# A change to a kernel

A Trainium2 kernel in Tile for eight cores. Each change is traced through the code before it is run; then its result is given, and at the end why.

## The inputs

From the reference program:

~~~python
D_MODEL = 2048
BATCH = 1
SEQ = 256
DEPTH = 2
N_MIXERS = 2
N_A_LAYERS = (DEPTH + 1) // 2
N_B_LAYERS = DEPTH // 2
DA_HEAD_DIM = 128
DA_HEADS = D_MODEL // (2 * DA_HEAD_DIM)
SW_HEAD_DIM = 64
SW_HEADS = D_MODEL // SW_HEAD_DIM
SW_KV_HEADS = SW_HEADS // 8
SW_GROUP = SW_HEADS // SW_KV_HEADS
SW_QKV_WIDTH = (SW_HEADS + 2 * SW_KV_HEADS) * SW_HEAD_DIM
WINDOW = 128
Q_BLOCK = 128
D_FF = 4 * D_MODEL
ROPE_THETA = 10000.0
LN_EPS = 1e-5
ALPHA = (2 * DEPTH) ** 0.25
BETA = (8 * DEPTH) ** -0.25
N_MOD = 6
kernel_name = "hybrid_diffattn_swa_sink_deepnorm_adaln"
_drawn_inputs = setup_float32
def setup_float32(seed: int = 0) -> dict:
    key = jax.random.key(0)
    ks = jax.random.split(key, 24)
    f32 = jnp.float32
    def nrm(k, shape, s):
        return jax.random.normal(k, shape, f32) * s
    D = D_MODEL
    return {
        "x": nrm(ks[0], (BATCH, SEQ, D), 1.0),
        "c": nrm(ks[1], (BATCH, D), 1.0),
        "w_ada": nrm(ks[2], (DEPTH, D, N_MOD * D), 0.2 * D ** -0.5),
        "b_ada": nrm(ks[3], (DEPTH, N_MOD * D), 0.02),
        "ln_mix_g": 1.0 + nrm(ks[4], (DEPTH, D), 0.02),
        "ln_mix_b": nrm(ks[5], (DEPTH, D), 0.02),
        "ln_mlp_g": 1.0 + nrm(ks[6], (DEPTH, D), 0.02),
        "ln_mlp_b": nrm(ks[7], (DEPTH, D), 0.02),
        "w_up": nrm(ks[8], (DEPTH, D, D_FF), D ** -0.5),
        "w_down": nrm(ks[9], (DEPTH, D_FF, D), BETA * D_FF ** -0.5),
        "a_w_qkv": nrm(ks[10], (N_A_LAYERS, D, 3 * D), D ** -0.5),
        "a_w_o": nrm(ks[11], (N_A_LAYERS, D, D), BETA * D ** -0.5),
        "a_lambda_q1": nrm(ks[12], (N_A_LAYERS, DA_HEAD_DIM), 0.1),
        "a_lambda_k1": nrm(ks[13], (N_A_LAYERS, DA_HEAD_DIM), 0.1),
        "a_lambda_q2": nrm(ks[14], (N_A_LAYERS, DA_HEAD_DIM), 0.1),
        "a_lambda_k2": nrm(ks[15], (N_A_LAYERS, DA_HEAD_DIM), 0.1),
        "a_subln_g": 1.0 + nrm(ks[16], (N_A_LAYERS, 2 * DA_HEAD_DIM), 0.02),
        "b_w_qkv": nrm(ks[17], (N_B_LAYERS, D, SW_QKV_WIDTH), D ** -0.5),
        "b_b_qkv": nrm(ks[18], (N_B_LAYERS, SW_QKV_WIDTH), 0.02),
        "b_sinks": nrm(ks[19], (N_B_LAYERS, SW_HEADS), 0.5),
        "b_w_o": nrm(ks[20], (N_B_LAYERS, D, D), BETA * D ** -0.5),
        "b_b_o": nrm(ks[21], (N_B_LAYERS, D), 0.02),
    }
def setup_float32(seed=0):
    import zlib
    import numpy as np
    out = dict(_drawn_inputs(seed))
    spreads = {}
    factors = {'a_lambda_q2': 3.091,
     'a_lambda_k2': 3.1,
     'a_subln_g': 22.42,
     'b_b_qkv': 7.227,
     'b_sinks': 8.0,
     'b_b_o': 3.819}
    for name, (base, spread) in spreads.items():
        noise = np.random.default_rng([zlib.crc32(name.encode()), seed]).standard_normal(out[name].shape)
        drawn = base * np.exp(spread * noise) if base else spread * noise
        out[name] = __import__('jax').numpy.asarray(drawn.astype(out[name].dtype))
    for name, factor in factors.items():
        out[name] = (out[name] * factor).astype(out[name].dtype)
    return out
def setup_inputs():
    return {k: jnp.asarray(v).astype(jnp.bfloat16) for k, v in setup_float32(0).items()}
~~~

## The kernel

This version passes the check below. Parts that the changes do not touch are left out, as marked.

~~~python
import math
import numpy as np
import ml_dtypes
from concourse import mybir, bass
F32 = mybir.dt.float32
BF = mybir.dt.bfloat16
ALU = mybir.AluOpType
ACT = mybir.ActivationFunctionType
AX = mybir.AxisListType.X
EPS = 1e-5
ALPHA = 4.0 ** 0.25
D = 2048
NEG = -1e30
GROUPS = [list(range(8))]
E8 = ("core_a", "core_b", "hbm")
def input_shard_spec():
    col3 = (None, None, E8)
    return {
        "w_up": col3,
        "w_down": (None, E8, None),
        "a_w_o": col3,
        "b_w_o": col3,
        "ln_mix_g": (None, E8),
        "ln_mix_b": (None, E8),
        "b_b_o": (None, E8),
        "b_sinks": (None, E8),
    }
def _tables():
    t = np.arange(256, dtype=np.float64)
    def rope(dim):
        inv = 1.0 / (10000.0 ** (np.arange(0, dim, 2, dtype=np.float64) / dim))
        ang = inv[:, None] * t[None, :]
        c, s = np.cos(ang), np.sin(ang)
        return np.concatenate([c, c], 0), np.concatenate([-s, s], 0)
    ca, sa = rope(128)
    cb, sb = rope(64)
    cb, sb = np.tile(cb, (2, 1)), np.tile(sb, (2, 1))
# ... lines 38 to 56 left out
def kernel(tc, ins, outs):
# ... lines 58 to 61 left out
    NA, NB = 1024, 1920
    NSEM = 40
    SYNC = mybir.DependencyInfo(mybir.DependencyClass.Sync, mybir.DependencyReason.DATA)
# ... lines 65 to 77 left out
    ):
        crow = cp.tile([16, 128], BF, name="crow")
        nc.scalar.dma_start(out=crow[:], in_=ins["c"][0].rearrange("(k p) -> k p", p=128))
        cst = cp.tile([128, NB], BF, name="cst")
        csu = cp.tile([128, 256], BF, name="csu")
        nc.scalar.dma_start(out=cst[:, 0:128], in_=table[:, 0:128])
        rowa = cp.tile([12, 256], BF, name="rowa")
        nc.scalar.dma_start(out=rowa[:], in_=ins["b_ada"][:, :].rearrange("l (s n) -> (l s) n", s=6)[:, bass.ds(ap_ * 256, 256)])
        nc.scalar.preload_act_table(ACT.Silu)
        xo = cp.tile([128, 2, 256], BF, name="xo")
        nc.sync.dma_start(out=xo[:], in_=x_in[0][:, bass.ds(sp * 256, 256)].rearrange("(h p) d -> p h d", p=128))
        rowb = cp.tile([8, 256], BF, name="rowb")
        rowc = cp.tile([6, 256], BF, name="rowc")
        nc.vector.memset(rowc[:], 0.0)
        row8 = cp.tile([8, 2, 256], BF, name="row8")
        sink = cp.tile([128, 4], BF, name="sink")
        bq = ins["b_b_qkv"][0]
        def small_loads_b():
            for n, nm in enumerate(("a_lambda_q1", "a_lambda_k1", "a_lambda_q2", "a_lambda_k2")):
                nc.gpsimd.dma_start(out=rowb[n // 2:1 + n // 2, 128 * (n % 2):128 * (n % 2) + 128], in_=ins[nm][:, :])
            nc.gpsimd.dma_start(out=rowb[2:3, :], in_=ins["a_subln_g"][:, :])
            for n, nm in enumerate(("ln_mix_g", "ln_mix_b")):
                nc.gpsimd.dma_start(out=rowb[3 + 2 * n:5 + 2 * n, :], in_=ins[nm][:, :])
            nc.gpsimd.dma_start(out=rowb[7:8, :], in_=ins["b_b_o"][:, :])
        def small_loads_c():
            gp = nc.gpsimd.partition_id()
            for n, nm in enumerate(("ln_mlp_g", "ln_mlp_b")):
                nc.gpsimd.dma_start(out=rowc[2 * n:2 + 2 * n, :], in_=ins[nm][:, bass.ds(gp * 256, 256)])
                nc.gpsimd.dma_start(out=row8[:, n, :], in_=ins[nm][1].rearrange("(c n) -> c n", c=8))
            nc.gpsimd.dma_start(out=rowc[4:5, :], in_=bq[bass.ds(gp * 256, 256)].unsqueeze(0))
            nc.gpsimd.dma_start(out=rowc[5:6, 0:64], in_=bq[bass.ds((gp // 2) * 64 + 2048, 64)].unsqueeze(0))
            nc.gpsimd.dma_start(out=rowc[5:6, 64:128], in_=bq[bass.ds((gp // 2) * 64 + 2304, 64)].unsqueeze(0))
            nc.gpsimd.dma_start(out=sink[:], in_=ins["b_sinks"][0].partition_broadcast(128))
        queue = []
        units = {}
        def throttled(i):
            if len(queue) >= 3:
                tc.add_manual_dep(i.ins, queue[-3].ins.name, SYNC, reason="throttle")
            queue.append(i)
        W = {}
        def load(srcs, shape, key):
            t = wp.tile([128, 4096], BF, name="wt", tag="w")
            v = t[:].rearrange("p (a b) -> p a b", b=shape)
            half = 2048 // shape
            for a0 in range(2):
                for n, (s, c0, c1) in enumerate(srcs):
                    sl = slice(a0 * half, a0 * half + half)
                    i = nc.sync.dma_start(out=v[:, sl, c0:c1], in_=s[:, sl, :])
                    throttled(i)
                    if n == 0:
                        units[key + (a0,)] = i
            W[key] = v
        def kview(w):
            return w.rearrange("(k p) n -> p k n", p=128)
        def load_ada(l, s):
            v = kview(ins["w_ada"][l])
            load([(v[:, :, bass.ds(sp * 256 + 2048 * s, 256)], 0, 256)], 256, ("ada", l, s))
# ... lines 135 to 138 left out
        def load_mlp_up(l):
            v = kview(ins["w_up"][l])
            for n in range(4):
                load([(v[:, :, 256 * n:256 * n + 256], 0, 256)], 256, ("up", l, n))
        def load_mlp_down(l):
            v = kview(ins["w_down"][l])
            for n in range(4):
                load([(v[:, :, 512 * n:512 * n + 512], 0, 512)], 512, ("dn", l, n))
# ... lines 147 to 181 left out
        warm = cp.tile([128, 4], F32, name="warm")
        nc.vector.memset(warm[:], 0.0)
        ones = cp.tile([128, 128], BF, name="ones")
        nc.vector.memset(ones[:], 1.0)
        onesd = cp.tile([128, 2], BF, name="onesd")
        nc.vector.memset(onesd[:], 1.0 / D)
        epst = cp.tile([128, 1], F32, name="epst")
        nc.vector.memset(epst[:], EPS)
        pc = px.tile([128, 1024], BF, name="pc", tag="ax")
        nc.tensor.transpose(pc[:, 0:16], crow[:], ident[0:16, 0:16])
        cact = cp.tile([128, 16], BF, name="cact")
        nc.scalar.activation(cact[:], pc[:, 0:16], ACT.Silu)
        nc.scalar.preload_act_table_set("natural_log_exp_and_others")
        xT = cp.tile([128, 2, 2, 128], BF, name="xT")
        p = pm.tile([128, 2, 2, 128], BF, name="ptx", tag="mm")
# ... lines 197 to 200 left out
        pt = px.tile([128, 1024], BF, name="pt", tag="ax")
        for j in range(2):
            nc.tensor.transpose(pt[:, 12 * j:12 * j + 12], rowa[:, 128 * j:128 * j + 128], ident[0:12, 0:12])
        cola = cp.tile([128, 2, 12], F32, name="cola")
        nc.vector.tensor_copy(cola[:].rearrange("p a b -> p (a b)"), pt[:, 0:24])
        def ada_b(l, s):
            return cola[:, :, 6 * l + s]
        mod = {}
        def ada(l, s):
            w = W["ada", l, s]
            p = px.tile([128, 512], F32, name="pada", tag="ax")
            for j in range(2):
                for k in range(16):
                    nc.tensor.matmul(p[:, j:j + 1], w[:, k, 128 * j:128 * j + 128], cact[:, k:k + 1], start=(k == 0), stop=(k == 15))
            m = cp.tile([128, 2], F32, name=f"mod{l}{s}")
            if s in (1, 2, 4, 5):
                nc.vector.scalar_tensor_tensor(m[:], p[:, 0:2], 1.0, ada_b(l, s), ALU.add, ALU.add)
            else:
                nc.vector.tensor_tensor(m[:], p[:, 0:2], ada_b(l, s), ALU.add)
            mod[l, s] = m
        HOLDS = [
            (("qkv0", 1, 0), ("h", 0, 1)),
            (("up", 0, 0, 0), ("o", 0, 0)),
            (("up", 0, 1, 0), ("o", 0, 1)),
            (("up", 0, 2, 0), ("su", 0, 0)),
            (("up", 0, 3, 0), ("su", 0, 1)),
        ]
        def dest(shape, name, dt=BF):
            return cp.tile(shape, dt, name=name)
        shared = {}
        distinct = []
        for h in range(2):
            bo = dest([128, 8, 256], f"bo{h}")
            bu = dest([128, 8, 260 if h == 0 else 256], f"bu{h}")
            bs = dest([128, 8, 2], f"bs{h}", F32)
            br = dest([128, 8, 64], f"br{h}")
            shared["h", 0, h] = shared["f", 1, h] = bu[:, :, 0:256]
            shared["res", 1, h] = br[:]
            for l in range(2):
                shared["o", l, h] = shared["r", l, h] = bo[:]
                shared["u", l, h] = shared["v", l, h] = bu[:]
                shared["su", l, h] = shared["sv", l, h] = bs[:]
            distinct += [bo, bu, bs, br]
        xwarm = dest([128, 8, 4], "xwarm", F32)
        xgate = dest([128, 8, 2], "xgate", F32)
        shared["warm"], shared["gate"] = xwarm[:], xgate[:]
        distinct += [xwarm, xgate]
        with tc.collective(replica_groups=GROUPS, shared_outs=[t[:] for t in distinct], sems=NSEM) as cc:
            sems = list(cc.sems)
            def send(key, src, **kw):
                d = shared[key]
                s = sems.pop()
                cc.remote_dma_broadcast_einops(d, src, remote_sem=s, **kw)
                cc.wait_inc(s, 16, acquire=[d])
            AG = dict(repeat="R p f -> S p R f")
            A2A = dict(rearrange="R p S f -> S p R f")
            send("warm", warm[:], **AG)
            small_loads_b()
            ev = {}
            ada(0, 1)
            ada(0, 0)
            for h in range(2):
                pay = payp.tile([128, 260], BF, name="payh", tag=f"pay{h}")
                for j in range(2):
                    ev["h", 0, h] = nc.vector.tensor_scalar(pay[:, 128 * j:128 * j + 128], xT[:, h, j, :], mod[0, 1][:, j:j + 1], mod[0, 0][:, j:j + 1], ALU.mult, ALU.add)
                send(("h", 0, h), pay[:, 0:256], **AG)
            load_rest()
            small_loads_c()
            def columns(rows, n, name):
                pt = px.tile([128, 1024], BF, name="pt" + name, tag="ax")
                for j in range(2):
                    nc.tensor.transpose(pt[:, n * j:n * j + n], rows[:, 128 * j:128 * j + 128], ident[0:n, 0:n])
                c = cp.tile([128, 2, n], F32, name="col" + name)
                nc.vector.tensor_copy(c[:].rearrange("p a b -> p (a b)"), pt[:, 0:2 * n])
                return c
# ... lines 276 to 279 left out
            lpf = cp.tile([128, 2], F32, name="lpf")
            onesf = cp.tile([128, 128], F32, name="onesf")
            nc.vector.memset(onesf[:], 1.0)
            nc.vector.tensor_tensor(lpf[:], colb[:, 0, 0:2], colb[:, 1, 0:2], ALU.mult)
            pl = px.tile([128, 512], F32, name="pl", tag="ax")
            nc.tensor.matmul(pl[:, 0:2], onesf[:], lpf[:], start=True, stop=True)
            lex = cp.tile([128, 2], F32, name="lex")
            nc.scalar.activation(lex[:], pl[:, 0:2], ACT.Exp)
            nlam = cp.tile([128, 1], F32, name="nlam")
            nc.vector.tensor_scalar(nlam[:], lex[:, 1:2], lex[:, 0:1], lam_init, ALU.subtract, ALU.subtract)
            gsub = cp.tile([128, 2], F32, name="gsub")
# ... lines 291 to 293 left out
            k0 = cp.tile([128, 2, 256], BF, name="k0")
            scale_a = 128 ** -0.5
            rot0 = {}
            def qkv0(h):
                d = shared["h", 0, h]
                for m in range(2):
                    qs = tp.tile([128, 2, 128], BF, name="qs", tag="qs", bufs=4)
                    p = pm.tile([128, 2, 128], F32, name="pqk", tag="mm")
# ... lines 302 to 307 left out
                pv = pm.tile([128, 512], F32, name="pv", tag="mm")
                for k in range(16):
                    nc.tensor.matmul(pv[:, 0:256], d[:, k // 2, (k % 2) * 128:(k % 2) * 128 + 128], W["qkv0", 2][:, k, :], start=(k == 0), stop=(k == 15))
                vt = cp.tile([128, 256], BF, name=f"vt{h}")
# ... lines 312 to 314 left out
            def rope0(h, m):
                hs = slice(h * 128, h * 128 + 128)
                qs = rot0[h, m]
                pr = pm.tile([128, 2, 128], F32, name="prot", tag="mm")
                nc.tensor.matmul(pr[:], perm_a, qs[:], start=True, stop=True)
                t1 = tp.tile([128, 2, 128], BF, name="t1", tag="t1")
                t2 = tp.tile([128, 2, 128], BF, name="t2", tag="t2")
                nc.vector.tensor_tensor(t1[:], qs[:], tCA[:, hs].unsqueeze(1).to_broadcast([128, 2, 128]), ALU.mult)
                nc.vector.tensor_tensor(t2[:], pr[:], tSA[:, hs].unsqueeze(1).to_broadcast([128, 2, 128]), ALU.mult)
                if m == 0:
                    qk[h] = cp.tile([128, 2, 128], BF, name=f"qr{h}")
                nc.vector.tensor_tensor(qk[h][:] if m == 0 else k0[:, :, hs], t1[:], t2[:], ALU.add)
            def attn0(h):
                nk = h + 1
                ks = slice(0, 128 * nk)
                s = psc.tile([128, 2, 256], F32, name="s", tag="s")
                for c in range(2):
                    nc.tensor.matmul(s[:, c, ks], qk[h][:, c, :], k0[:, c, ks], start=True, stop=False)
                    nc.tensor.matmul(s[:, c, h * 128:h * 128 + 128], ident, causal, start=False, stop=True)
                mx = tp.tile([128, 2], F32, name="mx")
                nc.vector.tensor_reduce(mx[:], s[:, 0:2, ks], AX, ALU.max, negate=True)
                e = tp.tile([128, 2, 256], BF, name="e", tag="e")
                sm = tp.tile([128, 2], F32, name="sm")
                for c in range(2):
                    nc.scalar.activation(e[:, c, ks], s[:, c, ks], ACT.Exp, bias=mx[:, c:c + 1], accum_out=sm[:, c:c + 1])
                yield
                rc = tp.tile([128, 3], F32, name="rc")
                nc.vector.reciprocal(rc[:, 0:2], sm[:])
                nc.vector.tensor_scalar(rc[:, 2:3], rc[:, 1:2], nlam[:], None, ALU.mult)
                a = tp.tile([128, 256], BF, name="a")
                nc.vector.tensor_scalar(a[:, ks], e[:, 0, ks], rc[:, 0:1], None, ALU.mult)
                nc.vector.scalar_tensor_tensor(a[:, ks], e[:, 1, ks], rc[:, 2:3], a[:, ks], ALU.mult, ALU.add)
                pt_ = px.tile([128, 1024], BF, name="pat", tag="ax")
                for b in range(nk):
                    nc.tensor.transpose(pt_[:, b * 128:b * 128 + 128], a[:, b * 128:b * 128 + 128], ident)
                aT = tp.tile([128, 256], BF, name="aT")
                nc.vector.tensor_copy(aT[:, ks], pt_[:, ks])
                yield
                po = pm.tile([128, 512], F32, name="po", tag="mm")
                for b in range(nk):
                    nc.tensor.matmul(po[:, 0:256], aT[:, b * 128:b * 128 + 128], vtok[b][:], start=(b == 0), stop=(b == nk - 1))
                sq = tp.tile([128, 256], BF, name="sq")
                rs = tp.tile([128, 1], F32, name="rs")
                nc.scalar.activation(sq[:], po[:, 0:256], ACT.Square, scale=1.0 / 16.0, accum_out=rs[:])
                nc.scalar.activation(rs[:], rs[:], ACT.Ln, bias=epst[:])
                nc.scalar.activation(rs[:], rs[:], ACT.Exp, scale=-0.5)
                on = tp.tile([128, 256], BF, name="on")
                nc.scalar.activation(on[:], po[:, 0:256], ACT.Copy, scale=rs[:])
                yield
                pt_ = px.tile([128, 1024], BF, name="pot", tag="ax")
                o = tp.tile([128, 2, 128], BF, name="o")
                for j in range(2):
                    nc.tensor.transpose(pt_[:, j * 128:j * 128 + 128], on[:, j * 128:j * 128 + 128], ident)
                for j in range(2):
                    ev["o", 0, h] = nc.vector.tensor_scalar(o[:, j, :], pt_[:, j * 128:j * 128 + 128], gsub[:, j:j + 1], None, ALU.mult)
                send(("o", 0, h), o[:].rearrange("p a b -> p (a b)"), **AG)
                yield
            k1 = cp.tile([128, 2, 256], BF, name="k1")
            ck = cp.tile([128, 2, 256], BF, name="ck")
            sk = cp.tile([128, 2, 256], BF, name="sk")
            ab_q = cp.tile([128, 3, 2], F32, name="abq")
            def tables1():
                for h in range(2):
                    v1[h] = cp.tile([128, 2, 128], BF, name=f"vd{h}")
                    nc.vector.memset(v1[h][:], 0.0)
                for t, src in ((ck, tCB), (sk, tSB)):
                    nc.vector.memset(t[:], 0.0)
                    nc.vector.tensor_scalar(t[0:64, 0, :], src[0:64], 8.0, None, ALU.mult)
                    nc.vector.tensor_scalar(t[64:128, 1, :], src[64:128], 8.0, None, ALU.mult)
            def qkv1(h):
                hs = slice(h * 128, h * 128 + 128)
                wd = 130 if h == 0 else 128
                d = shared["v", 0, h].rearrange("p r (j t) -> p r j t", j=2)
                q1[h] = [None, None]
                def project(n):
                    p = pm.tile([128, 130], F32, name="pq1", tag="mm")
                    w = W["q1",] if n < 2 else W["kv1",]
                    c0 = 128 * n if n < 2 else 0
                    for k in range(16):
                        nc.tensor.matmul(p[:, 0:wd], w[:, k, c0:c0 + 128], d[:, k // 2, k % 2, 0:wd], start=(k == 0), stop=(k == 15))
                    return p
                def normalize(n, p):
                    if h == 0:
                        nc.vector.tensor_tensor(ab_q[:, n, :], p[:, 128:130], abq_bias[:, n, :], ALU.add)
                    t = tp.tile([128, 128], F32, name="tq", tag="tq")
                    nc.vector.scalar_tensor_tensor(t[:], st["v", 0, h][:, 0:128], ab_q[:, n, 0:1], p[:, 0:128], ALU.mult, ALU.subtract)
                    nc.vector.tensor_tensor(t[:], t[:], st["v", 0, h][:, 128:256], ALU.mult)
                    qs = tp.tile([128, 128], BF, name=f"qs1{n}")
                    nc.scalar.activation(qs[:], t[:], ACT.Identity, bias=ab_q[:, n, 1:2], scale=-1.0)
                    return qs
                def rope_q(n, qs):
                    pr = px.tile([128, 128], F32, name="prq", tag="ax")
                    nc.tensor.matmul(pr[:], perm_b, qs[:], start=True, stop=True)
                    t1 = tp.tile([128, 128], BF, name="t11", tag="t1")
                    t2 = tp.tile([128, 128], BF, name="t21", tag="t2")
                    q = cp.tile([128, 128], BF, name=f"q1r{h}{n}")
                    nc.vector.tensor_tensor(t1[:], qs[:], tCB[:, hs], ALU.mult)
                    nc.vector.tensor_tensor(t2[:], pr[:], tSB[:, hs], ALU.mult)
                    nc.vector.tensor_tensor(q[:], t1[:], t2[:], ALU.add)
                    q1[h][n] = q
                p = project(2)
                yield
                kv = normalize(2, p)
                p = project(0)
                pr = px.tile([128, 2, 128], F32, name="prk", tag="ax")
                nc.tensor.matmul(pr[:, 0, :], dup, kv[:], start=True, stop=True)
                nc.tensor.matmul(pr[:, 1, :], duprot, kv[:], start=True, stop=True)
                t3 = tp.tile([128, 2, 128], BF, name="t31")
                t4 = tp.tile([128, 2, 128], BF, name="t41")
                nc.vector.tensor_tensor(t3[:], pr[:, 0:1, :].to_broadcast([128, 2, 128]), ck[:, :, hs], ALU.mult)
                nc.vector.tensor_tensor(t4[:], pr[:, 1:2, :].to_broadcast([128, 2, 128]), sk[:, :, hs], ALU.mult)
                qs0 = normalize(0, p)
                nc.vector.tensor_tensor(k1[:, :, hs], t3[:], t4[:], ALU.add)
                yield
                p = project(1)
                pvt = px.tile([128, 1024], BF, name="pvt", tag="ax")
                nc.tensor.transpose(pvt[:, 0:128], kv[:], ident)
                for n in range(2):
                    nc.scalar.copy(v1[h][:, n, 64 * n:64 * n + 64], pvt[:, 64:128])
                rope_q(0, qs0)
                qs1 = normalize(1, p)
                yield
                rope_q(1, qs1)
            def attn1(h):
# ... lines 439 to 441 left out
                for m in range(2):
                    s = psc.tile([128, 2, 256], F32, name="s", tag="s")
                    nm = tp.tile([128, 2], F32, name=f"nm{m}")
                    e = tp.tile([128, 2, 256], BF, name=f"e1{m}", tag=f"e{m}")
                    sm = tp.tile([128, 2], F32, name=f"sm{m}")
                    es = tp.tile([128, 2], F32, name=f"es{m}")
                    c = slice(2 * m, 2 * m + 2)
                    for n in range(2):
                        nc.tensor.matmul(s[:, n, ks], q1[h][m][:], k1[:, n, ks], start=True, stop=False)
                        nc.tensor.matmul(s[:, n, ks], ident, wmask if h else causal, start=False, stop=True)
                    nc.vector.tensor_reduce(nm[:], s[:, :, ks], AX, ALU.max, negate=True)
                    nc.vector.tensor_tensor(nm[:], nm[:], nsink[:, c], ALU.min)
                    nc.vector.tensor_tensor(es[:], nm[:], sinkf[:, c], ALU.add)
                    for n in range(2):
                        nc.scalar.activation(e[:, n, ks], s[:, n, ks], ACT.Exp, bias=nm[:, n:n + 1], accum_out=sm[:, n:n + 1])
# ... lines 457 to 462 left out
                for m in range(2):
                    e, sm, es = pairs[m]
                    nc.vector.tensor_tensor(sm[:], sm[:], es[:], ALU.add)
                    nc.vector.reciprocal(sm[:], sm[:])
                    for n in range(2):
                        nc.vector.tensor_scalar(e[:, n, ks], e[:, n, ks], sm[:, n:n + 1], None, ALU.mult)
                    pt_ = px.tile([128, 2, 2, 128], BF, name="pat1", tag="ax")
# ... lines 470 to 472 left out
                    pT = tp.tile([128, 2, 2, 128], BF, name=f"pT{m}")
# ... lines 474 to 478 left out
                o = tp.tile([128, 2, 128], BF, name="o")
                for m in range(2):
                    po = pm.tile([128, 128], F32, name="po1", tag="mm")
# ... lines 482 to 487 left out
            def small(shape, name):
                return cp.tile(shape, F32, name=name)
            aff = {}
            def affine(kind, l, g, b, gate, ml, s_sc, s_sh):
                ab = cp.tile([128, 2, 2], BF, name=f"ab{kind}{l}")
                nc.vector.tensor_tensor(ab[:, :, 0], g, mod[ml, s_sc][:], ALU.mult)
                t = small([128, 2], f"abt{kind}{l}")
                nc.vector.tensor_tensor(t[:], b, mod[ml, s_sc][:], ALU.mult)
                nc.vector.tensor_tensor(ab[:, :, 1], t[:], mod[ml, s_sh][:], ALU.add)
                af = small([128, 2], f"af{kind}{l}")
                nc.vector.tensor_copy(af[:], ab[:, :, 0])
                ag = small([128, 2], f"ag{kind}{l}")
                nc.vector.tensor_tensor(ag[:], af[:], gate, ALU.mult)
                aff[kind, l] = (ab, af, ag, gate)
                for h in range(2):
                    ares(kind, l, h)
            ar = {}
            def ares(kind, l, h):
                if (kind, l) not in aff or (kind, l, h) not in res or (kind, l, h) in ar:
                    return
                t = zp.tile([128, 2, 128], F32, name="ares")
                for j in range(2):
                    nc.scalar.activation(t[:, j, :], res[kind, l, h][:, j, :], ACT.Copy, scale=aff[kind, l][1][:, j:j + 1])
                ar[kind, l, h] = t
            def push(kind, l, h, y):
                ab, af, ag, gate = aff[kind, l]
                wd = 130 if h == 0 else 128
                pay = payp.tile([128, 260], BF, name="pay", tag=f"pay{h}")[:, 0:2 * wd].rearrange("p (a b) -> p a b", a=2)
                if h == 0:
                    nc.vector.tensor_copy(pay[:, :, 128:130], ab[:])
                for j in range(2):
                    ev[kind, l, h] = nc.vector.scalar_tensor_tensor(pay[:, j, 0:128], y[:, j, 0:128], ag[:, j:j + 1], ar[kind, l, h][:, j, :], ALU.mult, ALU.add)
                send((kind, l, h), pay.rearrange("p a b -> p (a b)"), **AG)
                zt = zp.tile([128, 2, 128], BF, name="z")
                zz = tp.tile([128, 2, 128], BF, name="zz")
                for j in range(2):
                    nc.vector.scalar_tensor_tensor(zt[:, j, :], y[:, j, 0:128], gate[:, j:j + 1], res[kind, l, h][:, j, :], ALU.mult, ALU.add)
                nc.scalar.activation(zz[:], zt[:], ACT.Square)
                z[kind, l, h] = zt
                yield
                ps = px.tile([128, 512], F32, name="pst", tag="ax")
                for q, src in ((0, zt), (1, zz)):
                    for j in range(2):
                        nc.tensor.matmul(ps[:, q:q + 1], src[:, j, :], onesd[:, 0:1], start=(j == 0), stop=(j == 1))
                sp_ = tp.tile([128, 2], F32, name="stp")
                ev["s" + kind, l, h] = nc.scalar.copy(sp_[:], ps[:, 0:2])
                send(("s" + kind, l, h), sp_[:], **AG)
                yield
            def rstd_of(mean, name):
                nv = tp.tile([128, 1], F32, name="nv" + name)
                nc.vector.tensor_scalar(nv[:], mean[:, 0:1], mean[:, 0:1], mean[:, 1:2], ALU.mult, ALU.subtract)
                rs = tp.tile([128, 1], F32, name="rs" + name)
                nc.scalar.activation(rs[:], nv[:], ACT.Ln, bias=epst[:], scale=-1.0)
                nc.scalar.activation(rs[:], rs[:], ACT.Exp, scale=-0.5)
                return rs
            def stats(kind, l, h):
                d = shared["s" + kind, l, h]
                ss = tp.tile([128, 2], F32, name="ss")
                nc.vector.tensor_reduce(ss[:], d.rearrange("p r f -> p f r"), AX, ALU.add)
                rs = rstd_of(ss, "t")
                dg = tp.tile([128, 3, 128], BF, name="dg")
                nc.vector.tensor_scalar(dg[:, 0, :], ident, ss[:, 0:1], None, ALU.mult)
                nc.vector.tensor_scalar(dg[:, 1, :], ident, rs[:], None, ALU.mult)
                nc.vector.scalar_tensor_tensor(dg[:, 2, :], ident, rs[:], dg[:, 1, :], ALU.mult, ALU.subtract)
                yield
                ps = px.tile([128, 512], F32, name="pst2", tag="ax")
                nc.tensor.matmul(ps[:, 0:256], ones[:], dg[:, 0:2, :], start=True, stop=False)
                nc.tensor.matmul(ps[:, 128:256], ones[:], dg[:, 2, :], start=False, stop=True)
                t = zp.tile([128, 256], F32, name="st")
                nc.scalar.copy(t[:], ps[:, 0:256])
                st[kind, l, h] = t
                yield
            def residual(kind, l, h, nkey, ga, ba):
                s_ = st[kind, l, h]
                t = tp.tile([128, 2, 128], F32, name="rt", tag="rt")
                r = rp.tile([128, 2, 128], F32, name="res", tag="res")
                nc.vector.tensor_tensor(t[:], z[kind, l, h][:], s_[:, 0:128].unsqueeze(1).to_broadcast([128, 2, 128]), ALU.subtract)
                nc.vector.tensor_tensor(t[:], t[:], s_[:, 128:256].unsqueeze(1).to_broadcast([128, 2, 128]), ALU.mult)
                for j in range(2):
                    nc.scalar.activation(r[:, j, :], t[:, j, :], ACT.Identity, bias=ba[:, j:j + 1], scale=ga[:, j:j + 1])
                res[nkey + (h,)] = r
                ares(*nkey, h)
            def scaled(tag, src, m, add=None):
                r = small([128, 2], f"scl{tag}")
                if add is None:
                    nc.vector.tensor_scalar(r[:], src, m, None, ALU.mult)
                else:
                    nc.vector.scalar_tensor_tensor(r[:], src, m, add, ALU.mult, ALU.add)
                return r
            def wo(l, h):
                d = shared["o", l, h].rearrange("p r (j t) -> p r j t", j=2)
                p = pm.tile([128, 2, 256], F32, name="pwo", tag="mm")
                for j in range(2):
                    for k in range(16):
                        nc.tensor.matmul(p[:, j, 0:128], W["wo", l][:, k, j * 128:j * 128 + 128], d[:, k // 2, k % 2, :], start=(k == 0), stop=(k == 15))
                    if j == 0:
                        yield
                yield from push("u", l, h, p)
            def up(l, h):
                wd = 130 if h == 0 else 128
                d = shared["u", l, h].rearrange("p r (j t) -> p r j t", j=2)
                if h == 0:
                    hid[l] = cp.tile([128, 8, 256], BF, name="hid")
                    ab_up[l] = small([128, 8, 2], f"abup{l}")
                s_ = t = None
                def finish(n, t):
                    nc.vector.tensor_tensor(t[:], t[:], s_[:, 128:256], ALU.mult)
                    r = tp.tile([128, 128], F32, name="rup")
                    nc.scalar.activation(r[:], t[:], ACT.Relu, bias=ab_up[l][:, n, 1:2], scale=-1.0)
                    nc.scalar.activation(hid[l][:, n, h * 128:h * 128 + 128], r[:], ACT.Square)
                for n in range(8):
                    w = W["up", l, n // 2]
                    c0 = (n % 2) * 128
                    p = pm.tile([128, 512], F32, name="pup", tag="mm")
                    for k in range(16):
                        nc.tensor.matmul(p[:, 0:wd], w[:, k, c0:c0 + 128], d[:, k // 2, k % 2, 0:wd], start=(k == 0), stop=(k == 15))
                    if n == 0:
                        yield
                        s_ = st["u", l, h]
                    if h == 0:
                        nc.vector.tensor_copy(ab_up[l][:, n, :], p[:, 128:130])
                    if n:
                        finish(n - 1, t)
                    t = tp.tile([128, 128], F32, name="tup")
                    nc.vector.scalar_tensor_tensor(t[:], s_[:, 0:128], ab_up[l][:, n, 0:1], p[:, 0:128], ALU.mult, ALU.subtract)
                    if n == 7:
                        finish(7, t)
                    yield
            def down0(h):
                src = cp.tile([128, 8, 256], BF, name=f"dsrc{h}")
                for g in range(4):
                    w = W["dn", 0, g]
                    for f in range(4):
                        if f % 2 == 0:
                            p = pm.tile([128, 2, 128], F32, name="pdn", tag="mm")
# ... lines 623 to 634 left out
            def fold0(h):
                d = shared["r", 0, h]
                p = pm.tile([128, 2, 128], F32, name="pfold", tag="mm")
                for r in range(8):
                    nc.tensor.matmul(p[:].rearrange("p a b -> p (a b)"), ident, d[:, r, :], start=(r == 0), stop=(r == 7))
                yield from push("v", 0, h, p)
            def resend(h):
                r = res["t", 1, h]
                src = cp.tile([128, 8, 2, 2, 16], BF, name=f"rsrc{h}")
                for j in range(2):
                    v = r[:, j, :].rearrange("p (s t) -> p s t", s=8)
                    nc.vector.tensor_copy(src[:, :, 0, j, :], v)
                    nc.vector.tensor_tensor(src[:, :, 1, j, :], v, src[:, :, 0, j, :], ALU.subtract)
                send(("res", 1, h), src[:].rearrange("p s a j t -> p s (a j t)"), **A2A)
            def down1(h):
                src = cp.tile([128, 8, 2, 16, 8], BF, name=f"dsrc{h}")
                for g in range(4):
                    w = W["dn", 1, g]
                    for f in range(4):
                        p = pm.tile([128, 128], F32, name="pdl", tag="mm")
# ... lines 655 to 668 left out
            grow = cp.tile([128, 2, 256], F32, name="grow")
            def rows1():
                pr = pm.tile([128, 512], F32, name="prow", tag="mm")
                nc.tensor.matmul(pr[:], sel8, row8[:].rearrange("p a b -> p (a b)"), start=True, stop=True)
                nc.scalar.copy(grow[:].rearrange("p a b -> p (a b)"), pr[:])
                nc.vector.tensor_copy(grpf[:], csu[:, 0:128])
            sel8 = csu[0:8, 128:256]
            grpf = small([128, 128], "grpf")
            def tail(h):
                d = shared["r", 1, h]
                dr = shared["res", 1, h].rearrange("p c (a j t) -> p a j t c", a=2, j=2)
                rst = tp.tile([128, 2, 2, 128], BF, name="rst")
                nc.vector.tensor_copy(rst[:].rearrange("p a j (t c) -> p (a j) t c", c=8), dr.rearrange("p a j t c -> p (a j) t c"))
                yield
                p = pm.tile([128, 2, 128], F32, name="pfl", tag="mm")
# ... lines 684 to 689 left out
                sp_ = tp.tile([128, 2], F32, name="sfp")
                junk = tp.tile([128, 256], BF, name="junk")
# ... lines 692 to 694 left out
                pg = px.tile([128, 512], F32, name="pg", tag="ax")
                nc.tensor.matmul(pg[:, 0:2], grpf[:], sp_[:], start=True, stop=True)
                mean = tp.tile([128, 2], F32, name="meanf")
                nc.vector.tensor_copy(mean[:], pg[:, 0:2])
                rs = rstd_of(mean, "f")
                t = tp.tile([128, 256], F32, name="tf")
                nc.vector.scalar_tensor_tensor(t[:], zt, mean[:, 0:1], grow[:, 0, :], ALU.subtract, ALU.mult)
                fo = tp.tile([128, 256], BF, name="fo")
# ... lines 703 to 706 left out
            def go(g, n=99):
                for _ in range(n):
                    if next(g, g) is g:
                        break
# ... lines 711 to 729 left out
            for h in range(2):
                res["u", 0, h] = rp.tile([128, 2, 128], F32, name="res", tag="res")
                nc.vector.tensor_scalar(res["u", 0, h][:], xT[:, h], ALPHA, None, ALU.mult)
            ada(0, 4)
            go(ab_)
            ada(0, 3)
            affine("u", 0, mix_g[0], mix_b[0], mod[0, 2], 0, 4, 3)
            wa, wb = wo(0, 0), wo(0, 1)
            go(wa)
            go(wb)
            colc = columns(rowc, 6, "c")
            mlp_g, mlp_b = [[colc[:, :, 2 * n + l] for l in range(2)] for n in range(2)]
            abq_bias = cp.tile([128, 3, 2], F32, name="abqb")
# ... lines 743 to 745 left out
            nsink = cp.tile([128, 4], F32, name="nsink")
            nc.vector.tensor_scalar(nsink[:], sink[:], -1.0, None, ALU.mult)
            sinkf = cp.tile([128, 4], F32, name="sinkf")
# ... lines 749 to 768 left out
            go(db, 2)
            ada(1, 1)
            ada(1, 0)
            affine("v", 0, mlp_g[0], mlp_b[0], mod[0, 5], 1, 1, 0)
            fa, fb = fold0(0), fold0(1)
            go(fa, 1)
            go(db, 1)
            go(fa)
            residual("u", 0, 1, ("v", 0), ga0, ba0)
            tables1()
# ... lines 779 to 786 left out
            go(aa, 1)
            go(qa)
            go(aa, 1)
            go(fb)
            ada(1, 2)
            go(aa, 2)
            go(aa)
            go(sb, 1)
            go(qb, 1)
            go(sb)
            go(qb, 2)
            wa, wb = wo(1, 0), wo(1, 1)
            ga1 = scaled("a1", mlp_g[0], ALPHA)
            gb = small([128, 2], "gbo")
# ... lines 801 to 803 left out
            go(wa, 1)
            go(ab_, 1)
            go(qb)
            ada(1, 4)
            ada(1, 3)
            affine("u", 1, mix_g[1], mix_b[1], mod[1, 2], 1, 4, 3)
            go(wa, 1)
            go(ab_, 1)
            go(wa)
            residual("v", 0, 1, ("u", 1), ga1, ba1)
            ga2 = scaled("a2", mix_g[1], ALPHA)
            ba2 = scaled("b2", mix_b[1], ALPHA)
            ua, ub = up(1, 0), up(1, 1)
            sa, sb = stats("u", 1, 0), stats("u", 1, 1)
            go(ab_)
            go(sa, 1)
            go(ua, 1)
            go(sa)
            go(ua, 1)
            go(wb)
            go(ua, 4)
            ada(1, 5)
            send("gate", mod[1, 5][:], **AG)
            rows1()
            go(sb, 1)
            go(ua)
            go(ub, 1)
# ... lines 831 to 849 left out
            for unit, event in HOLDS:
                tc.add_manual_dep(units[unit].ins, ev[event].ins.name, SYNC, reason="hold")
~~~

## The check

Each version is built for the chip and then run in the instruction-level simulator with its race detector on. The run must end, and the outputs must be finite and agree with the reference within bounds. A version can fail by a data race, a semaphore race, a deadlock, NaN or inf, wrong values, a read of memory that it has not written, or a refusal by the build. The simulator fills memory that was never written with NaN and refuses most reads of bytes that still belong to an earlier tile. Tile gives a tile its slot at its first write; tiles of one tag take their slots in the order in which the code first writes them, while other ready work may be reordered; a deadlock over slots is found when the kernel is built. The race detector takes semaphore waits and drains, with what follows from them, as order. Queue order serves between TensorE's matmuls and transposes, except in the row-tile case below; on another engine it does not order a compute instruction's write after an earlier compute instruction's read, whatever the distance. It also counts as data races, when nothing orders them, two engines on one PSUM bank and 32-partition quadrant, reads included; two matmuls from different row tiles of one tiling mode into one bank and quadrant; and two Pool instructions in which different Q7 cores both read or both write the same 16 partitions, the cores being counted from each operand's start partition. A wait on an engine's compute instruction covers its earlier compute instructions. Most reads of SBUF or PSUM bytes last written under another tensor's name are refused, padding included.

## Change 1, to the kernel above

~~~diff
--- before.py
+++ after.py
@@ -222,8 +222,8 @@
             (("qkv0", 1, 0), ("h", 0, 1)),
             (("up", 0, 0, 0), ("o", 0, 0)),
             (("up", 0, 1, 0), ("o", 0, 1)),
-            (("up", 0, 2, 0), ("su", 0, 0)),
-            (("up", 0, 3, 0), ("su", 0, 1)),
+            (("up", 0, 2, 0), ("u", 0, 0)),
+            (("up", 0, 3, 0), ("u", 0, 1)),
         ]
         def dest(shape, name, dt=BF):
             return cp.tile(shape, dt, name=name)
@@ -231,16 +231,16 @@
         distinct = []
         for h in range(2):
             bo = dest([128, 8, 256], f"bo{h}")
-            bu = dest([128, 8, 260 if h == 0 else 256], f"bu{h}")
-            bs = dest([128, 8, 2], f"bs{h}", F32)
+            wd = 264 if h == 0 else 260
+            bu = dest([128, 8, wd], f"bu{h}")
             br = dest([128, 8, 64], f"br{h}")
             shared["h", 0, h] = shared["f", 1, h] = bu[:, :, 0:256]
             shared["res", 1, h] = br[:]
             for l in range(2):
                 shared["o", l, h] = shared["r", l, h] = bo[:]
                 shared["u", l, h] = shared["v", l, h] = bu[:]
-                shared["su", l, h] = shared["sv", l, h] = bs[:]
-            distinct += [bo, bu, bs, br]
+                shared["su", l, h] = shared["sv", l, h] = bu[:, :, wd - 4:wd].bitcast(F32)
+            distinct += [bo, bu, br]
         xwarm = dest([128, 8, 4], "xwarm", F32)
         xgate = dest([128, 8, 2], "xgate", F32)
         shared["warm"], shared["gate"] = xwarm[:], xgate[:]
@@ -260,7 +260,7 @@
             ada(0, 1)
             ada(0, 0)
             for h in range(2):
-                pay = payp.tile([128, 260], BF, name="payh", tag=f"pay{h}")
+                pay = payp.tile([128, 264], BF, name="payh", tag=f"pay{h}")
                 for j in range(2):
                     ev["h", 0, h] = nc.vector.tensor_scalar(pay[:, 128 * j:128 * j + 128], xT[:, h, j, :], mod[0, 1][:, j:j + 1], mod[0, 0][:, j:j + 1], ALU.mult, ALU.add)
                 send(("h", 0, h), pay[:, 0:256], **AG)
@@ -317,19 +317,21 @@
                 qs = rot0[h, m]
                 pr = pm.tile([128, 2, 128], F32, name="prot", tag="mm")
                 nc.tensor.matmul(pr[:], perm_a, qs[:], start=True, stop=True)
-                t1 = tp.tile([128, 2, 128], BF, name="t1", tag="t1")
-                t2 = tp.tile([128, 2, 128], BF, name="t2", tag="t2")
+                t1 = tp.tile([128, 2, 128], BF, name="t1", tag=f"t1{m}")
+                t2 = tp.tile([128, 2, 128], BF, name="t2", tag=f"t2{m}")
                 nc.vector.tensor_tensor(t1[:], qs[:], tCA[:, hs].unsqueeze(1).to_broadcast([128, 2, 128]), ALU.mult)
                 nc.vector.tensor_tensor(t2[:], pr[:], tSA[:, hs].unsqueeze(1).to_broadcast([128, 2, 128]), ALU.mult)
                 if m == 0:
-                    qk[h] = cp.tile([128, 2, 128], BF, name=f"qr{h}")
-                nc.vector.tensor_tensor(qk[h][:] if m == 0 else k0[:, :, hs], t1[:], t2[:], ALU.add)
+                    qk[h] = (t1, t2)
+                else:
+                    nc.vector.tensor_tensor(k0[:, :, hs], t1[:], t2[:], ALU.add)
             def attn0(h):
                 nk = h + 1
                 ks = slice(0, 128 * nk)
                 s = psc.tile([128, 2, 256], F32, name="s", tag="s")
                 for c in range(2):
-                    nc.tensor.matmul(s[:, c, ks], qk[h][:, c, :], k0[:, c, ks], start=True, stop=False)
+                    for n in range(2):
+                        nc.tensor.matmul(s[:, c, ks], qk[h][n][:, c, :], k0[:, c, ks], start=(n == 0), stop=False)
                     nc.tensor.matmul(s[:, c, h * 128:h * 128 + 128], ident, causal, start=False, stop=True)
                 mx = tp.tile([128, 2], F32, name="mx")
                 nc.vector.tensor_reduce(mx[:], s[:, 0:2, ks], AX, ALU.max, negate=True)
@@ -384,7 +386,7 @@
             def qkv1(h):
                 hs = slice(h * 128, h * 128 + 128)
                 wd = 130 if h == 0 else 128
-                d = shared["v", 0, h].rearrange("p r (j t) -> p r j t", j=2)
+                d = shared["v", 0, h][:, :, 0:2 * wd].rearrange("p r (j t) -> p r j t", j=2)
                 q1[h] = [None, None]
                 def project(n):
                     p = pm.tile([128, 130], F32, name="pq1", tag="mm")
@@ -405,13 +407,11 @@
                 def rope_q(n, qs):
                     pr = px.tile([128, 128], F32, name="prq", tag="ax")
                     nc.tensor.matmul(pr[:], perm_b, qs[:], start=True, stop=True)
-                    t1 = tp.tile([128, 128], BF, name="t11", tag="t1")
-                    t2 = tp.tile([128, 128], BF, name="t21", tag="t2")
-                    q = cp.tile([128, 128], BF, name=f"q1r{h}{n}")
+                    t1 = tp.tile([128, 128], BF, name="t11", tag=f"t1{n}")
+                    t2 = tp.tile([128, 128], BF, name="t21", tag=f"t2{n}")
                     nc.vector.tensor_tensor(t1[:], qs[:], tCB[:, hs], ALU.mult)
                     nc.vector.tensor_tensor(t2[:], pr[:], tSB[:, hs], ALU.mult)
-                    nc.vector.tensor_tensor(q[:], t1[:], t2[:], ALU.add)
-                    q1[h][n] = q
+                    q1[h][n] = (t1, t2)
                 p = project(2)
                 yield
                 kv = normalize(2, p)
@@ -447,7 +447,8 @@
                     es = tp.tile([128, 2], F32, name=f"es{m}")
                     c = slice(2 * m, 2 * m + 2)
                     for n in range(2):
-                        nc.tensor.matmul(s[:, n, ks], q1[h][m][:], k1[:, n, ks], start=True, stop=False)
+                        for i in range(2):
+                            nc.tensor.matmul(s[:, n, ks], q1[h][m][i][:], k1[:, n, ks], start=(i == 0), stop=False)
                         nc.tensor.matmul(s[:, n, ks], ident, wmask if h else causal, start=False, stop=True)
                     nc.vector.tensor_reduce(nm[:], s[:, :, ks], AX, ALU.max, negate=True)
                     nc.vector.tensor_tensor(nm[:], nm[:], nsink[:, c], ALU.min)
@@ -464,8 +465,8 @@
                     e, sm, es = pairs[m]
                     nc.vector.tensor_tensor(sm[:], sm[:], es[:], ALU.add)
                     nc.vector.reciprocal(sm[:], sm[:])
-                    for n in range(2):
-                        nc.vector.tensor_scalar(e[:, n, ks], e[:, n, ks], sm[:, n:n + 1], None, ALU.mult)
+                    nc.vector.tensor_scalar(e[:, 0, ks], e[:, 0, ks], sm[:, 0:1], None, ALU.mult)
+                    nc.scalar.activation(e[:, 1, ks], e[:, 1, ks], ACT.Copy, scale=sm[:, 1:2])
                     pt_ = px.tile([128, 2, 2, 128], BF, name="pat1", tag="ax")
                     for n in range(2):
                         for b in range(nk):
@@ -512,26 +513,25 @@
             def push(kind, l, h, y):
                 ab, af, ag, gate = aff[kind, l]
                 wd = 130 if h == 0 else 128
-                pay = payp.tile([128, 260], BF, name="pay", tag=f"pay{h}")[:, 0:2 * wd].rearrange("p (a b) -> p a b", a=2)
+                whole = payp.tile([128, 264], BF, name="pay", tag=f"pay{h}")[:, 0:2 * wd + 4]
+                pay = whole[:, 0:2 * wd].rearrange("p (a b) -> p a b", a=2)
+                zt = zp.tile([128, 2, 128], BF, name="z")
+                zz = tp.tile([128, 2, 128], BF, name="zz")
+                for j in range(2):
+                    nc.vector.scalar_tensor_tensor(zt[:, j, :], y[:, j, 0:128], gate[:, j:j + 1], res[kind, l, h][:, j, :], ALU.mult, ALU.add)
+                nc.scalar.activation(zz[:], zt[:], ACT.Square)
+                for j in range(2):
+                    nc.vector.scalar_tensor_tensor(pay[:, j, 0:128], y[:, j, 0:128], ag[:, j:j + 1], ar[kind, l, h][:, j, :], ALU.mult, ALU.add)
                 if h == 0:
                     nc.vector.tensor_copy(pay[:, :, 128:130], ab[:])
-                for j in range(2):
-                    ev[kind, l, h] = nc.vector.scalar_tensor_tensor(pay[:, j, 0:128], y[:, j, 0:128], ag[:, j:j + 1], ar[kind, l, h][:, j, :], ALU.mult, ALU.add)
-                send((kind, l, h), pay.rearrange("p a b -> p (a b)"), **AG)
-                zt = zp.tile([128, 2, 128], BF, name="z")
-                zz = tp.tile([128, 2, 128], BF, name="zz")
-                for j in range(2):
-                    nc.vector.scalar_tensor_tensor(zt[:, j, :], y[:, j, 0:128], gate[:, j:j + 1], res[kind, l, h][:, j, :], ALU.mult, ALU.add)
-                nc.scalar.activation(zz[:], zt[:], ACT.Square)
                 z[kind, l, h] = zt
                 yield
                 ps = px.tile([128, 512], F32, name="pst", tag="ax")
                 for q, src in ((0, zt), (1, zz)):
                     for j in range(2):
                         nc.tensor.matmul(ps[:, q:q + 1], src[:, j, :], onesd[:, 0:1], start=(j == 0), stop=(j == 1))
-                sp_ = tp.tile([128, 2], F32, name="stp")
-                ev["s" + kind, l, h] = nc.scalar.copy(sp_[:], ps[:, 0:2])
-                send(("s" + kind, l, h), sp_[:], **AG)
+                ev[kind, l, h] = nc.vector.tensor_copy(whole[:, 2 * wd:2 * wd + 4].bitcast(F32), ps[:, 0:2])
+                send((kind, l, h), whole, **AG)
                 yield
             def rstd_of(mean, name):
                 nv = tp.tile([128, 1], F32, name="nv" + name)
@@ -580,12 +580,11 @@
                 for j in range(2):
                     for k in range(16):
                         nc.tensor.matmul(p[:, j, 0:128], W["wo", l][:, k, j * 128:j * 128 + 128], d[:, k // 2, k % 2, :], start=(k == 0), stop=(k == 15))
-                    if j == 0:
-                        yield
+                    yield
                 yield from push("u", l, h, p)
             def up(l, h):
                 wd = 130 if h == 0 else 128
-                d = shared["u", l, h].rearrange("p r (j t) -> p r j t", j=2)
+                d = shared["u", l, h][:, :, 0:2 * wd].rearrange("p r (j t) -> p r j t", j=2)
                 if h == 0:
                     hid[l] = cp.tile([128, 8, 256], BF, name="hid")
                     ab_up[l] = small([128, 8, 2], f"abup{l}")
@@ -637,6 +636,7 @@
                 p = pm.tile([128, 2, 128], F32, name="pfold", tag="mm")
                 for r in range(8):
                     nc.tensor.matmul(p[:].rearrange("p a b -> p (a b)"), ident, d[:, r, :], start=(r == 0), stop=(r == 7))
+                yield
                 yield from push("v", 0, h, p)
             def resend(h):
                 r = res["t", 1, h]
@@ -735,6 +735,7 @@
             ada(0, 3)
             affine("u", 0, mix_g[0], mix_b[0], mod[0, 2], 0, 4, 3)
             wa, wb = wo(0, 0), wo(0, 1)
+            go(wa, 3)
             go(wa)
             go(wb)
             colc = columns(rowc, 6, "c")
@@ -771,7 +772,7 @@
             ada(1, 0)
             affine("v", 0, mlp_g[0], mlp_b[0], mod[0, 5], 1, 1, 0)
             fa, fb = fold0(0), fold0(1)
-            go(fa, 1)
+            go(fa, 2)
             go(db, 1)
             go(fa)
             residual("u", 0, 1, ("v", 0), ga0, ba0)
@@ -784,44 +785,50 @@
             go(qa, 1)
             go(sa)
             go(qa, 2)
+            go(fb, 1)
             go(aa, 1)
             go(qa)
             go(aa, 1)
+            ada(1, 2)
+            go(aa, 1)
+            go(fb, 1)
+            go(aa, 1)
             go(fb)
-            ada(1, 2)
-            go(aa, 2)
             go(aa)
-            go(sb, 1)
-            go(qb, 1)
-            go(sb)
-            go(qb, 2)
             wa, wb = wo(1, 0), wo(1, 1)
             ga1 = scaled("a1", mlp_g[0], ALPHA)
             gb = small([128, 2], "gbo")
             nc.vector.tensor_tensor(gb[:], mod[1, 2][:], bo_col, ALU.mult)
             ba1 = scaled("b1", mlp_b[0], ALPHA, gb[:])
             residual("v", 0, 0, ("u", 1), ga1, ba1)
+            go(sb, 1)
+            go(qb, 1)
+            go(sb)
+            go(qb, 2)
+            ada(1, 4)
             go(wa, 1)
             go(ab_, 1)
             go(qb)
-            ada(1, 4)
+            go(wa, 1)
             ada(1, 3)
             affine("u", 1, mix_g[1], mix_b[1], mod[1, 2], 1, 4, 3)
             go(wa, 1)
             go(ab_, 1)
             go(wa)
+            go(ab_)
             residual("v", 0, 1, ("u", 1), ga1, ba1)
             ga2 = scaled("a2", mix_g[1], ALPHA)
             ba2 = scaled("b2", mix_b[1], ALPHA)
             ua, ub = up(1, 0), up(1, 1)
             sa, sb = stats("u", 1, 0), stats("u", 1, 1)
-            go(ab_)
             go(sa, 1)
             go(ua, 1)
             go(sa)
+            go(ua, 2)
+            go(wb, 3)
             go(ua, 1)
             go(wb)
-            go(ua, 4)
+            go(ua, 3)
             ada(1, 5)
             send("gate", mod[1, 5][:], **AG)
             rows1()
~~~

### Trace

1. The hunks in order.
   - HOLDS: the last two events become `("u", 0, h)`.
   - Destinations: `bs` goes. `bu` becomes 264 (h=0) or 260 (h=1) wide, and the `su`/`sv` view is its last 4 BF columns bitcast to F32.
   - `payh`: 264 wide.
   - `rope0`/`attn0`: tags `t1{m}`, `t2{m}`; the final add is gone for q, with two score matmuls in its place.
   - `qkv1`/`attn1`: `d` is sliced, q is kept as a pair, and there are three score matmuls per n.
   - Softmax scaling of `e[:, 1]` moves to ScalarE.
   - `push`: one payload, one send; z and zz come first.
   - `wo`, `fold0`: one more yield each; `up` slices `d`.
   - Schedule: `go` counts change, and `sb`, `ada(1,2)`, `ada(1,4)`, `ab_` move.

2. Payload sizes.
   - h=0: `wd`=130, so `whole` is 0:264. `pay[:, j, 0:128]` and `pay[:, :, 128:130]` fill 0:260, and the bitcast copy fills 260:264.
   - h=1: `wd`=128. The two j writes fill 0:256, and the copy fills 256:260.
   - The destinations have 264 and 260 columns, so the send shapes match.
   - No byte of `whole` is sent unwritten.

3. Is the bitcast view aligned? Row strides are 528 and 520 bytes, and the starts inside a row are 520 and 512. All are multiples of 4, as the Trainium skill's SBUF page requires for an fp32 operand. The view is [128, 8, 2], which `d.rearrange("p r f -> p f r")` in `stats` takes. The copy into `whole` reads PSUM and writes SBUF on VectorE, which is legal.

4. Who writes the statistics before `stats` reads? `send((kind, l, h), whole)` calls `cc.wait_inc(s, 16, acquire=[d])` with `d` = all of `bu`. The last four columns belong to that acquire, so the reduce is ordered after it. The name is still `bu`. The h transfer fills only 0:256, and only those columns are read then. `NSEM` = 40 now serves fewer sends, and every core pops in the same program order.

5. Can a peer overwrite `bu` while another core still reads it?
   - u,0,h over h,0,h: the sender needs every core's o,0,h. That follows `attn0(h)`, which consumes q, k and v of `qkv0(h)`.
   - v,0,h over u,0,h: the sender's `fold0` needs every core's r,0,h. That should follow the `hid` columns of half h; the `down0` lines are partly left out. `finish` needs `s_`, so both the projections and the statistics read are behind it.
   - u,1,h over v,0,h: `wo(1, h)` needs every core's o,1,h, hence q1, k1 and v1 of half h. `normalize` reads `st["v", 0, h]`, so the reduce over the new columns is finished as well.
   - The chain that protected the payload columns therefore covers the statistics columns too.

6. Does a matmul see the extra columns? `up` and `qkv1` take `[:, :, 0:2 * wd]` before splitting j, giving 2×130 or 2×128. The statistics bytes stay out of the moving operand.

7. Score accumulation in `attn0`. For c=0: n=0 has `start=True`, n=1 does not, and the causal matmul adds. Then c=1 starts in the same 2 KiB bank and clears bits. The PSUM page says data stays, and group c=0 is already complete. `attn1` runs the same shape: i=0 starts, i=1 adds, the mask adds, for each n in turn. Since k·(t1+t2) = k·t1 + k·t2, the sum is right, with one bf16 rounding fewer.

8. Lifetimes of the q pairs. Tags `t10`/`t20` carry rope0(0,0), rope0(1,0), then `rope_q(0)` of both halves; `t11`/`t21` carry k of layer 0 and `rope_q(1)`. No other printed tile has those tags. With two slots, rope0(1,0) takes the second. The third use waits for `attn0(0)`'s matmuls, which are earlier work. In layer 1, `aa` has finished before `go(qb, 2)` writes `t10` for h=1. Could one slot deadlock rope0(1,0) against `attn0(0)`? The `tp` depth and the layer-0 call order are not printed, so no failure is shown. Space moves by a few hundred bytes per tag slot, offset by the removed `qr` and `q1r` tiles.

9. Softmax scaling. `e[:, 0, ks]` on VectorE and `e[:, 1, ks]` on ScalarE are disjoint, and both follow the reciprocal. `ACT.Copy` with a [P,1] scale is legal. The transposes read both after tracked dependencies.

10. Order within `push`. VectorE reads y, `res` and `ar`, with one PSUM tensor each; `zz` then reads `zt`. The mean matmuls follow the yield, and `tensor_copy` takes `ps` after their stop. Moving the send to segment two only delays it. The HOLDS event exists, because `ev[kind, l, h]` is now that copy, at the place of the old `su` event. The held loads depend on nothing that needs those weights: `up(0, ·)` consumes them later.

11. Generator counts.
    - `wo`: j0 | j1 | products | send.
    - `go(wa, 3)` then `go(wa)` simply finishes.
    - `fold0`: fold | products | send. `go(fa, 2)` reaches products, as the old `go(fa, 1)` did.
    - fb: fold, products, then the rest, with `residual("u", 0, 1, ...)` before it, so `res` and `ar` exist.
    - Layer 1 wa: j0, j1, then `affine("u", 1, ...)`, then products. `residual("v", 0, 0, ...)` is earlier, so `ar["u", 1, 0]` exists.
    - wb: products come after `residual("v", 0, 1, ...)`.
    - ua: `go(sa)` sets `st` before `go(ua, 2)` reads it. The steps before `ada(1, 5)` end at n=5, using weight n//2=2, the same tile as the old n=4.

12. Could a slot cycle arise? `pfold` of fb holds an `mm` slot across aa steps that may use `po1`; the old `wo` already held one across attn1 steps, and the PE order puts the fold complete before. `ada(1, 4)` moves before wo j0, but earlier it also ran while `wo`'s weights were still held, so no extra weight tile is live. z, `st` and `ares` are first written before their residuals in the former order or later.

13. Forecast: no fault follows from the printed lines. The riskiest access is the statistics read from the tail of `bu` while peers may send the next payload. It closes through `normalize`'s and `finish`'s use of `st`, ahead of o and r. The unprinted depths of `tp` and `pm` leave a small risk of a slot deadlock.

Verdict before the run: it passes the check (chance of passing: 81 in 100).

### Result

The version produced NaN or inf.

~~~text
concourse.bass_interp.WorkerFailure: Worker process crashed during simulation: 2 (exit code 1), 3 (exit code 1), 7 (exit code 1), 8 (exit code 1)
Worker 2 raised bass_rust.NonfiniteError: pay_856 has 2 nan elements, 0.005918560606060606%
(The other workers' errors are in this exception's `raised`, and on stderr.)
~~~

## Trying a fix

Worker 2's line counts 2 NaNs in `pay_856`; 2 / 0.00005918560606 is 33792 = 128 × 264, the whole h=0 payload read as BF. `push` fills columns 0:260 with BF and 260:264 with two F32 statistics through the changed line's `bitcast(F32)`. `send` then reads those words as BF pairs. An F32 word's low half holds arbitrary mantissa bits: about one pattern in 256 has an all-ones BF exponent, and a tile has 256 such halves. So finite statistics very likely give the NaNs; the h=1 payload has the same slip. The four columns must hold finite BF values that keep the precision. A rounded value plus its remainder, as in `resend`, does this without retyping the shared destination; `stats` sums both parts.

~~~diff
--- before.py
+++ after.py
@@ -240,5 +240,5 @@
                 shared["o", l, h] = shared["r", l, h] = bo[:]
                 shared["u", l, h] = shared["v", l, h] = bu[:]
-                shared["su", l, h] = shared["sv", l, h] = bu[:, :, wd - 4:wd].bitcast(F32)
+                shared["su", l, h] = shared["sv", l, h] = bu[:, :, wd - 4:wd]
             distinct += [bo, bu, br]
         xwarm = dest([128, 8, 4], "xwarm", F32)
@@ -531,5 +531,6 @@
                     for j in range(2):
                         nc.tensor.matmul(ps[:, q:q + 1], src[:, j, :], onesd[:, 0:1], start=(j == 0), stop=(j == 1))
-                ev[kind, l, h] = nc.vector.tensor_copy(whole[:, 2 * wd:2 * wd + 4].bitcast(F32), ps[:, 0:2])
+                nc.vector.tensor_copy(whole[:, 2 * wd:2 * wd + 2], ps[:, 0:2])
+                ev[kind, l, h] = nc.vector.tensor_tensor(whole[:, 2 * wd + 2:2 * wd + 4], ps[:, 0:2], whole[:, 2 * wd:2 * wd + 2], ALU.subtract)
                 send((kind, l, h), whole, **AG)
                 yield
@@ -543,6 +544,7 @@
             def stats(kind, l, h):
                 d = shared["s" + kind, l, h]
-                ss = tp.tile([128, 2], F32, name="ss")
+                ss = tp.tile([128, 4], F32, name="ss")
                 nc.vector.tensor_reduce(ss[:], d.rearrange("p r f -> p f r"), AX, ALU.add)
+                nc.vector.tensor_tensor(ss[:, 0:2], ss[:, 0:2], ss[:, 2:4], ALU.add)
                 rs = rstd_of(ss, "t")
                 dg = tp.tile([128, 3, 128], BF, name="dg")
~~~

Every payload column is now a real BF number, so the send meets no stray bit pattern. Widths stay 264 and 260, and no tile is added; `ss` grows by 8 bytes. Value and remainder keep about 16 mantissa bits of each statistic, far finer than the BF inputs `zt` and `zz`. The subtraction reads only one PSUM operand. What remains is a second fault in the reordered schedule, such as a race or a deadlock, that this early stop hid. Chance of passing: 85 in 100.

The patched version passed the check.

The run confirms that finite BF payloads end the NaN report, and no second fault showed in this check; it was not run on a chip. The patch removes the stray NaN patterns from both payload widths and keeps the single send. It gives up full fp32 statistics for about 16 mantissa bits and adds two small VectorE operations, one in `push` and one in `stats`. "The four columns must hold finite BF values that keep the precision" is too strong: they keep it only in part, and sending under an F32 type was not tried.

## Why change 1 failed

The deciding rule follows from the message's count: elements are judged under the dtype with which they are read, here BF, and not under the F32 view that wrote them. The scan likely fires where the send reads the tile; the message names no instruction. Before the change, an F32 tile and an F32 destination carried the sums.

On a chip the push would move the same bytes and `stats` would read them back as F32, so only the checker objects (not run).

The trace in hindsight. Step 3 stopped short, though what it states holds. It asked "Is the bitcast view aligned?", found multiples of 4, and added that the copy "reads PSUM and writes SBUF on VectorE, which is legal". Step 2 had confirmed only that the send shapes match and that "No byte of `whole` is sent unwritten". Neither asked how the fp32 words look under the BF dtype with which `whole` is sent.

The printed code showed the clash: the BF `whole`, the `.bitcast(F32)` write and the un-bitcast `send`, beside a check that lists "NaN or inf" among its failures. The earlier kernel avoided it with `sp_ = tp.tile([128, 2], F32, name="stp")` sent to an F32 `bs`.

Step 13's "no fault follows from the printed lines" was false, and so was the verdict built on it. It ranked the read of the `bu` tail as riskiest and overlooked the send. The slot deadlock that it left open did not show: the patched version passes with the same schedule and tags. The step counts in 11 hold on recount: `ua` does stop at n=5 before `ada(1, 5)`.

To carry over. When a change packs fp32 words into a bf16 tile through a bitcast, check under which dtype each later reader, a send included, takes those bytes: arbitrary low halves can read as NaN although every fp32 value is finite.
